# A change to a kernel

A Trainium2 kernel in raw Bass. Each change is traced through the code before it is run; then its result is given, and at the end why.

## The inputs

From the reference program:

~~~python
D_MODEL = 1024
BATCH = 1
SEQ = 512
DEPTH = 1
CHUNK = 64
N_LEFT_CHUNKS = 8
BAND = (N_LEFT_CHUNKS + 1) * CHUNK
ATT_HEADS = 8
ATT_HEAD_DIM = 64
D_ATT = ATT_HEADS * ATT_HEAD_DIM
D_CONV = D_MODEL // 2
CONV_WIDTH = 3
MAX_REL = 128
N_REL = 2 * MAX_REL + 1
EPS = 1e-6
NEG_BIG = -1e30
IN_SIZES = (D_ATT, D_ATT, D_ATT, D_ATT, D_CONV, D_CONV, D_CONV, D_CONV, D_MODEL, D_MODEL)
IN_COLS = sum(IN_SIZES)
IN_SPLITS = tuple(int(s) for s in np.cumsum(IN_SIZES)[:-1])
DEPTH_2 = 2
HEAD_DIM = 128
N_HEADS_A = 4
A_WIDTH = N_HEADS_A * HEAD_DIM
IDX_HEADS = 8
IDX_DIM = 64
IDX_TOPK_MAX = 256
N_HEADS_B = 4
GLA_DK = 64
GLA_DV = 128
GLA_GATE_RANK = 16
GLA_TAU = 16.0
B_WIDTH = N_HEADS_B * GLA_DV
N_HEADS_C = 8
C_WIDTH = N_HEADS_C * HEAD_DIM
SB_QBLOCK = 128
ROPE_THETA = 500000.0
ROPE_FRACTION = 4
D_FF = 4 * D_MODEL
N_EVEN = (DEPTH_2 + 1) // 2
N_ODD = DEPTH_2 // 2
AB_PROJ = sum(AB_SIZES)
_drawn_inputs = setup_inputs
def setup_inputs(seed=0):
    out = dict(first_inputs(seed))
    for name, value in second_inputs(seed + 1).items():
        if name != "x":
            out[name + "_2"] = value
    return out
def setup_inputs(seed=0):
    import zlib
    import numpy as np
    out = dict(_drawn_inputs(seed))
    spreads = {}
    factors = {'rel_bias': 4.642,
     'conv_b': 4.54,
     'gq_a_2': 8.0,
     'gk_a_2': 8.0,
     'b_gate_2': 2.978,
     'g_gla_2': 6.639,
     'gq_c_2': 8.0,
     'gk_c_2': 8.0}
    for name, (base, spread) in spreads.items():
        noise = np.random.default_rng([zlib.crc32(name.encode()), seed]).standard_normal(out[name].shape)
        drawn = base * np.exp(spread * noise) if base else spread * noise
        out[name] = __import__('jax').numpy.asarray(drawn.astype(out[name].dtype))
    for name, factor in factors.items():
        out[name] = (out[name] * factor).astype(out[name].dtype)
    return out
~~~

## The kernel

This version passes the check below. Parts that the changes do not touch are left out, as marked.

~~~python
from contextlib import ExitStack
import numpy as np
import concourse.bass as bass
from concourse import mybir
P = 128
S = 512
D = 1024
KC = D // P
NT = S // P
TW = 256
CH = 64
NCH = S // CH
EPS = 1e-6
NEG = -1e30
INVALID = -3.0e38
TAKEN = -3.4e38
TOPK = 128
F = mybir.dt.float32
R = mybir.dt.float32r
# ... lines 20 to 26 stand in the diff
_t = _b = 0
for _n, _i, _nt, _nb in STAGES:
    TILE0[_n], BLOCK0[_n] = _t, _b
    _t += _i * _nt
    _b += _i * _nb
N_TILES = _t + _t % 2
PER = {n: (nt, nb) for n, _, nt, nb in STAGES}
(G_NORM, G_FINAL, G_MIX0, G_FFN0, G_MIX1, G_FFN1) = range(0, 48, 8)
CW0, CW1, CW2, CB = 48, 52, 56, 60
GQA, GKA, GGLA, GQC, GKC, BGATE, NPAR = 64, 65, 66, 67, 68, 69, 71
C_ID, C_P, C_GM, NSMALL = 0, 128, 256, 384
C_SN = C_GM
OFF = [0, 128, 384, 768]
CBANK = [0, 0, 1, 2]
COFF = [0, 128, 0, 0]
TOFF = [0, 512, 896, 1152]
TBANK = [0, 1, 2, 2]
TBOFF = [0, 0, 0, 256]
class Step:
    def __init__(self, name, i):
        self.i, (self.nt, self.nb) = i, PER[name]
        self.t0, self.b0 = TILE0[name], BLOCK0[name]
        if isinstance(i, int):
            self.t0, self.b0, self.i = self.t0 + i * self.nt, self.b0 + i * self.nb, None
    def _at(self, base, per):
        return base if self.i is None else self.i * per + base
    def tile(self, k):
        return self._at(self.t0 + k, self.nt)
    def slot(self, k):
        return (self.t0 + k) % 2
    def tile_use(self, k):
        assert self.i is None or self.nt % 2 == 0
        return self._at((self.t0 + k) // 2, self.nt // 2)
    def bank(self, k):
        return (self.b0 + k) % 2
    def block_use(self, k):
        return self._at((self.b0 + k) // 2, self.nb // 2)
class Tally:
    def __init__(self, eng, sem):
        self.eng, self.sem, self.done, self.k, self.i, self.per = eng, sem, 0, 0, None, 0
# ... lines 67 to 70 left out
        self.done, self.i, self.k = self.done + n * self.per, None, 0
    def step(self, ins):
        ins.then_inc(self.sem, 1)
        if self.i is None:
            self.done += 1
            self.eng.wait_ge(self.sem, self.done)
        else:
            self.k += 1
            self.eng.wait_ge(self.sem, self.i * self.per + (self.done + self.k))
def build(nc, xT, wst, par_d, wg_d, rb_d, small_d, swap_d, tab_d, out):
    with ExitStack() as ctx:
        def sb(name, shape, dt=F):
            return ctx.enter_context(nc.sbuf_tensor(name, shape, dt))
        def sem(name):
            return ctx.enter_context(nc.semaphore(name))
        raw = [sb(f"raw{s}", [P, KC, TW]) for s in range(2)]
        wh = [sb(f"wh{s}", [P, KC, TW], R) for s in range(2)]
        wl = [sb(f"wl{s}", [P, KC, TW], R) for s in range(2)]
        h = sb("h", [P, KC, S])
        nh = sb("nh", [P, KC, S], R)
        nl = sb("nl", [P, KC, S], R)
        ch = sb("ch", [P, KC, S], R)
        cl = sb("cl", [P, KC, S], R)
        mh, ml, oh, ol = ch, cl, nh, nl
        wide = sb("wide", [P, 16, S])
        tmp = sb("tmp", [P, 8, S])
# ... lines 97 to 99 left out
        sq = sb("sq", [P, 2, S])
# ... lines 101 to 111 left out
        iw = sb("iw", [P, NT, 8])
        top8 = sb("top8", [P, 3, 8])
        ps = {b: ctx.enter_context(nc.psum_tensor(f"ps_{b}", [P, S], F))
              for b in ("G0", "G1", "C0", "C1", "C2", "AV", "ST", "SX")}
        ident = small[:, C_ID:C_ID + P]
        bias = tabs[:].rearrange("p a n -> p (a n)").rearrange("p (h n) -> p h n", h=8)
        nmax, ssum, rsum, eps_c, one_r = cols[:, 0:4], cols[:, 4:8], cols[:, 8:12], cols[:, 12:13], cols[:, 13:14]
        gq_scaled = cols[:, 14:15]
        rt = cols[:, 24:28]
        gain2 = sb("gain2", [P, KC])
        acc = [fb[:, n, :] for n in range(2)]
        far_eps = wide[:, 7, :]
        bfar = cols[:, 16:24]
# ... lines 125 to 130 stand in the diff
        consts_set, dve_set = sem("consts_set"), sem("dve_set")
        pool_step = sem("pool_step")
        dve_step, act_step = sem("dve_step"), sem("act_step")
        tanh_set, v_set = sem("tanh_set"), sem("v_set")
        s_max, s_exp, s_rec, p_ready = sem("s_max"), sem("s_exp"), sem("s_rec"), sem("p_ready")
        cat_lo, y_lo, hid_sq, hid_hi, hid_lo = (sem(n) for n in ("cat_lo", "y_lo", "hid_sq", "hid_hi", "hid_lo"))
        h_final = sem("h_final")
        sq_ready, sq_added, sq_used, acc_set = (sem(n) for n in ("sq_ready", "sq_added", "sq_used", "acc_set"))
        masks_set = sem("masks_set")
        r_set, carried = sem("r_set"), sem("carried")
        st_x, st_y, st_applied = sem("st_x"), sem("st_y"), sem("st_applied")
        n_f, n_hi, n_lo = sem("n_f"), sem("n_hi"), sem("n_lo")
        tables_in = sem("tables_in")
        rope_x, rope_c, rope_out, x_set = sem("rope_x"), sem("rope_c"), sem("rope_out"), sem("x_set")
        idx_acc = sem("idx_acc")
        g_log, g_scan, g_exp, g_prod, g_silu = (sem(n) for n in ("g_log", "g_scan", "g_exp", "g_prod", "g_silu"))
        sp_log, a_ready = sem("sp_log"), sem("a_ready")
        ob_lo = sem("ob_lo")
        stored = sem("stored")
        def passed(eng, sem_, n):
            eng.wait_ge(sem_, n + 1)
        use, count = {}, {}
        def book(bank, key):
            use[key] = (bank, count.get(bank, 0))
            count[bank] = count.get(bank, 0) + 1
        def book_scores(hd):
            for b in range(3):
                book(f"C{b}", ("score", hd, b))
        def book_turns(hd):
            for b in range(3):
                book(f"C{b}", ("turn", hd, b))
        MIX = (("C0", "C1", "C2"), ("ST", "SX", "AV"))
# ... lines 163 to 171 stand in the diff
                    assert b == "ST" or count.get(b, 0) == mix_use(i, b, n)
                    book(b, ("mix", i, b, n))
        book("AV", ("sum2",))
        book("AV", ("rt", 2))
        for r in range(5):
            book("SX", ("perm", r))
        book("SX", ("iw",))
        for p in range(2):
            book("SX", ("gate", p))
            for n in (range(16) if p == 0 else ()):
                book(f"C{n % 3}", ("idx", n))
            book("C0", ("turnk", p))
            if p == 0:
                for n in range(16, 20):
                    book(f"C{n % 3}", ("idx", n))
            book("C1", ("state", p, 0))
            book("C2", ("state", p, 1))
# ... lines 189 to 209 left out
        def settled(eng, key):
            b, n = use[key]
            passed(eng, moved[b], n + 1)
        def stands(eng, st, k):
            passed(eng, moved[f"G{st.bank(k)}"], st.block_use(k) + 1)
        def ready(eng, key):
            b, n = use[key]
            passed(eng, done[b], n + 1)
        def release(ins, key):
            ins.then_inc(moved[use[key][0]], 1)
        def bank_of(key):
            return ps[use[key][0]]
        def state_bank(p, c):
            return ("state", p, c // 4 + 2 * (c % 2)), c // 2 % 2 * 256
        STAT, SQ = {}, {}
        nst = nsq = 0
        for key in ([("norm", 0), ("norm", 2), ("norm", 1)] + [("gla", p, j) for p in range(2) for j in range(2)]
                    + [("qk", n) for n in range(8)] + [("norm", 3), ("norm", 4)]
                    + [("qk", n) for n in range(8, 24)] + [("norm", 5)]):
            STAT[key], SQ[key] = nst, nsq
            nst += 1
            nsq += {("norm", 2): 2 * KC, ("norm", 1): 0}.get(key, KC if key[0] == "norm" else 1)
        LO_OF = {0: 0, 2: 2, 3: 3, 4: 4, 5: 5}
        ADD_OF = {0: 0, 2: 8, 3: 24, 4: 32, 5: 40}
        GAIN = [par[:, b:b + KC] for b in (G_NORM, G_FINAL)] + [gain2] + [par[:, b:b + KC] for b in (G_FFN0, G_MIX1, G_FFN1)]
        tabA = (tabs[:, 0, :], tabs[:, 1, :])
        tabI = (tabs[:, 2, :], tabs[:, 3, :])
        HALVES = (((0, 0, 384), (1, 384, 384)), ((2, 768, 512),))
        def values_of(g):
            n = 3 if g % 2 else 12
            return wide[:, n:n + 2, :].rearrange("p a n -> p (a n)").rearrange("p (t n) -> p t n", t=NT)
        block = ctx.enter_context(nc.Block())
        @block.sync
        def _(sp):
            def load(slot, tile):
# ... lines 245 to 255 stand in the diff
            with nc.allow_non_contiguous_dma(reason="eight words to each partition"):
                sp.dma_start(bfar, far).then_inc(loaded, 16)
            HALF = TILE0["join1"] // 2
            def pair(i):
                for s in range(2):
                    sp.wait_ge(w_lo, i * 2 + (s - 1))
                    load(s, bass.ds(i * 2 + s, 1))
            with sp.Fori(1, HALF + 1) as i:
                pair(i)
            sp.wait_ge(s_max, 32)
            sp.dma_start(tabs[:], tab_d.rearrange("a p n -> p a n")).then_inc(tables_in, 16)
            passed(sp, done["C2"], mix_use(4, "C2", 0))
            sp.dma_start(wg[32:48, :], wg_d).then_inc(tables_in, 16)
            GLA_END = (TILE0["dsa"] + 1) // 2 + 1
            with sp.Fori(HALF + 1, GLA_END) as i:
                pair(i)
            ready(sp, ("gout", 1, 1))
            sp.dma_start(tabs[:, 0:2, :], tab_d[0:2].rearrange("a p n -> p a n")).then_inc(tables_in, 16)
            sp.dma_start(small[:, C_P:C_P + 2 * P], swap_d).then_inc(tables_in, 16)
            with sp.Fori(GLA_END, N_TILES // 2) as i:
                pair(i)
            for k in range(KC):
                stands(sp, Step("ffn1", 3), 8 + k)
                sp.dma_start(out[k * P:(k + 1) * P, :], h[:, k, :]).then_inc(stored, 16)
            sp.wait_ge(stored, 16 * KC)
        @block.tensor
        def _(pe):
            mm = nc.tensor.matmul
            booked = {}
            def take(key):
                b, n = use[key]
                assert booked.get(b, 0) == n, (key, booked.get(b, 0), n)
                booked[b] = n + 1
                passed(pe, moved[b], n)
            def take_block(st, k):
                passed(pe, moved[f"G{st.bank(k)}"], st.block_use(k))
                return ps[f"G{st.bank(k)}"]
            def give_block(ins, st, k):
                ins.then_inc(done[f"G{st.bank(k)}"], 1)
            def need_tile(st, k):
                pe.wait_ge(w_lo, st.tile(k) + 1)
            def three(o, ah, al, bh, bl, first, last):
                mm(o, ah, bh, start=first, stop=False)
                mm(o, ah, bl, start=False, stop=False)
                return mm(o, al, bh, start=False, stop=last)
            def project(st, k, tile, col, xh, xl, chunks=range(KC), xoff=0, each=None, end=False):
                o = take_block(st, k)
                s = st.slot(tile)
                chunks = list(chunks)
                for c in chunks:
                    if each is not None:
                        each(c)
                    last = three(o[:], wh[s][:, c, col:col + P], wl[s][:, c, col:col + P],
                                 xh[:, c - xoff, :], xl[:, c - xoff, :], c == chunks[0], c == chunks[-1])
                give_block(last, st, k)
            def project_some(st, k, xh, xl, chunks, first, last):
                o = take_block(st, k) if first else ps[f"G{st.bank(k)}"]
                s, col = st.slot(k // 2), k % 2 * P
                for c in chunks:
                    ins = three(o[:], wh[s][:, c, col:col + P], wl[s][:, c, col:col + P], xh[:, c, :], xl[:, c, :],
# ... lines 316 to 318 left out
            def project_v(st, k, tile, half, xh=mh, xl=ml, each=None):
                o = take_block(st, k)
                s = st.slot(tile)
                for a in range(2):
                    t = 2 * half + a
                    for c in range(KC):
                        if each is not None:
                            each(KC * a + c)
                        last = three(o[:, a * TW:(a + 1) * TW], xh[:, c, t * P:(t + 1) * P],
                                     xl[:, c, t * P:(t + 1) * P], wh[s][:, c, :],
                                     wl[s][:, c, :], c == 0, c == KC - 1)
                give_block(last, st, k)
            def norm_stat(n):
                pe.wait_ge(sq_added, ADD_OF[n] + (2 * KC if n == 2 else KC))
                if n == 2:
                    take(("sum2",))
                    mm(ps["AV"][:], ones[:], acc[1], start=True, stop=True).then_inc(done["AV"], 1)
                    pe.sem_inc(sq_used, 1)
                if n:
                    pe.wait_ge(st_applied, STAT[("norm", n)])
                mm(ps["ST"][:], ones[:], acc[0], start=True, stop=True).then_inc(sq_used, 1)
            def token_scales(n, r, at):
                take(("rt", n))
                pe.wait_ge(r_set, at)
                for t in range(NT):
                    last = mm(bank_of(("rt", n))[:, t:t + 1], r[:, t * P:(t + 1) * P], ones[:, 0:1] if n == 0 else ident[:, 0:1], start=True, stop=True)
                last.then_inc(done[use[("rt", n)][0]], 1)
            def head_stat(key):
                q = SQ[key]
                pe.wait_ge(st_applied, STAT[key])
                pe.wait_ge(sq_ready, q + 1)
                mm(ps["ST"][:], ones[:], sq[:, q % 2, :], start=True, stop=True).then_inc(sq_used, 1)
            def scores(hd, q, k, rows):
# ... lines 352 to 354 left out
                for t in range(NT):
# ... lines 356 to 361 left out
                    if t:
                        last.then_inc(done[f"C{CBANK[t]}"], 1)
            def turns(hd, need):
                for b in range(3):
                    take(("turn", hd, b))
                for j in range(NT):
                    for t in range(j, NT):
                        if j == 0:
                            need(t)
                        last = nc.tensor.transpose(
                            ps[f"C{TBANK[j]}"][:, TBOFF[j] + (t - j) * P:TBOFF[j] + (t - j + 1) * P],
                            Sb[:, OFF[t] + j * P:OFF[t] + (j + 1) * P], ident)
                    if j != 2:
                        last.then_inc(done[f"C{TBANK[j]}"], 1)
            def weigh(v, rows, turned):
                for j in range(NT):
                    passed(pe, moved[f"C{TBANK[j]}"], turned(TBANK[j]))
                    last = mm(ps["AV"][rows, j * P:S], v(j), PT[:, TOFF[j]:TOFF[j] + (NT - j) * P],
                              start=j == 0, stop=j == NT - 1)
                return last
# ... lines 382 to 404 stand in the diff
                    if k % 2 == 0:
                        need_tile(st, k // 2)
                    project(st, k, k // 2, k % 2 * P, nh, nl)
            pe.wait_ge(loaded, 16 * 3)
            pe.wait_ge(st_applied, 1)
            with pe.Fori(0, 4) as i:
                st = Step("mix1", i)
                qs, ks = tmp[:, 0, :], tmp[:, 1, :]
                def block_(k):
                    if k % 2 == 0:
                        need_tile(st, k // 2)
                    project(st, k, k // 2, k % 2 * P, nh, nl)
                def sc():
                    stands(pe, st, 0)
                    stands(pe, st, 1)
# ... lines 420 to 422 left out
                    for t in range(NT):
                        w = (t + 1) * P
                        for a in range(2):
                            rows, b = slice(64 * a, 64 * a + 64), MIX[a][CBANK[t]]
                            ins = mm(ps[b][:, COFF[t]:COFF[t] + w], qs[rows, t * P:(t + 1) * P], ks[rows, 0:w],
                                     start=True, stop=True)
                            if t:
                                ins.then_inc(done[b], 1)
                def tr(a):
                    for b in MIX[a]:
                        passed(pe, moved[b], mix_use(i, b, 1))
                    for j in range(NT):
                        b = MIX[a][TBANK[j]]
                        for t in range(j, NT):
                            if j == 0:
                                pe.wait_ge(p_ready, i * 8 + (4 * a + t + 1))
                            ins = nc.tensor.transpose(ps[b][:, TBOFF[j] + (t - j) * P:TBOFF[j] + (t - j + 1) * P],
                                                      MIX_Sb[a][:, OFF[t] + j * P:OFF[t] + (j + 1) * P], ident)
                        if j != 2:
                            ins.then_inc(done[b], 1)
                def av():
                    passed(pe, moved["AV"], mix_use(i, "AV", 2))
                    pe.wait_ge(v_set, i * 2 + 2)
                    for j in range(NT):
                        for a in range(2):
                            b = MIX[a][TBANK[j]]
                            passed(pe, moved[b], mix_use(i, b, 2))
                            ins = mm(ps["AV"][64 * a:64 * a + 64, j * P:S], tmp[:, 2, j * P + 64 * a:j * P + 64 * a + 64],
                                     MIX_PT[a][:, TOFF[j]:TOFF[j] + (NT - j) * P], start=j == 0, stop=j == NT - 1)
                    ins.then_inc(done["AV"], 1)
# ... lines 453 to 474 left out
            def out_projection(name, xh, xl, need, chunks=range(KC)):
                with pe.Fori(0, 2) as i:
                    st = Step(name, i)
                    for t in range(2):
                        need_tile(st, t)
                        for c in range(2):
                            project(st, 2 * t + c, t, c * P, xh, xl, chunks,
                                    each=need if c == t == 0 else None)
            out_projection("out1", nh, nl, lambda c: pe.wait_ge(y_lo, c + 1))
            def fed_by(n):
                def each(c):
# ... lines 486 to 516 left out
            for p in range(2):
# ... lines 518 to 523 left out
                            last = nc.tensor.transpose(ps["SX"][:, t * 8:t * 8 + 8],
                                                       wide[0:8, 15, t * P:(t + 1) * P], ident[0:8, 0:8])
# ... lines 526 to 548 left out
                            last = nc.tensor.transpose(ps["C0"][:, t * P:(t + 1) * P], kd[:, t * P:(t + 1) * P], ident)
# ... lines 550 to 579 left out
                for a in range(2):
# ... lines 581 to 586 left out
                    for t in range(NT):
                        last = mm(o[:, t * P:(t + 1) * P], vg[:, t, a * P:(a + 1) * P],
                                  PT[:, a * S + t * P:a * S + (t + 1) * P], start=t == 0, stop=False,
                                  skip_group_check=True)
                    for c in range(1, NCH):
                        last = mm(o[:, c * CH:(c + 1) * CH],
                                  states[rows, (c - 1) * 256 + a * P:(c - 1) * 256 + (a + 1) * P],
                                  qe[rows, c * CH:(c + 1) * CH], start=False, stop=c == NCH - 1,
                                  skip_group_check=True)
# ... lines 596 to 733 left out
        def _(act):
            A = nc.scalar.activation
            chain = Tally(act, act_step)
            def split(st, k, kb=None):
                kb = 2 * k if kb is None else kb
                s = st.slot(k + 1)
                act.wait_ge(raw_full[s], st.tile_use(k + 1) * 16 + 16)
                passed(act, done["G1"], st.block_use(kb))
                A(wh[s][:], raw[s][:], ACT.Copy).then_inc(w_hi, 1)
            def ready_block(st, k):
                passed(act, done[f"G{st.bank(k)}"], st.block_use(k) + 1)
                return ps[f"G{st.bank(k)}"]
            def copy_out(dst, st, k, scale=1.0, src=lambda o: o[:]):
                o = ready_block(st, k)
                A(dst, src(o), ACT.Copy, scale=scale).then_inc(moved[f"G{st.bank(k)}"], 1)
            def square(key, src):
                q, m = SQ[key], STAT[key]
                after_norm = [k for k in STAT if STAT[k] == m - 1][0][0] == "norm"
                act.wait_ge(sq_used, m if after_norm else m - 1)
                A(sq[:, q % 2, :], src, ACT.Square).then_inc(sq_ready, 1)
            def rsqrt(key):
                act.wait_ge(st_x, STAT[key] + 1)
                chain.step(A(tmp[:, 5, :], tmp[:, 7, :], ACT.Ln))
                chain.step(A(tmp[:, 5, :], tmp[:, 5, :], ACT.Exp, scale=-0.5))
                A(tmp[:, 6, :], tmp[:, 5, :], ACT.Square).then_inc(st_y, 1)
# ... lines 759 to 762 left out
            def feed(n, c, odd):
                if not isinstance(c, int):
                    act.sem_inc(carried, 1)
                A(chunk(mh, c), chunk(h, c), ACT.Copy, scale=col_at(GAIN[n], c)).then_inc(n_hi, 1)
                for a in range(2 if n == 2 else 1):
                    j, b = (c * 2 + a, a) if n == 2 else (c, odd)
                    act.wait_ge(sq_added, j + (ADD_OF[n] - 1))
                    if not isinstance(c, int):
                        act.sem_inc(carried, 1)
                    A(sq[:, (SQ[("norm", n)] + b) % 2, :], chunk(h, c), ACT.Square,
                      scale=col_at(GAIN[1], c) if a else 1.0).then_inc(sq_ready, 1)
            def exp_scores(hh, at):
                for t in range(NT):
                    act.wait_ge(s_max, at(t))
                    w = (t + 1) * P
                    A(Sb[:, OFF[t]:OFF[t] + w], Sb[:, OFF[t]:OFF[t] + w], ACT.Exp, bias=nmax[:, t:t + 1],
                      accum_out=ssum[:, t:t + 1]).then_inc(s_exp, 1)
            def turned_out(at):
                for b, (lo, w) in enumerate(((0, 512), (512, 384), (896, 384))):
                    passed(act, done[f"C{b}"], at(b))
                    A(PT[:, lo:lo + w], ps[f"C{b}"][:, 0:w], ACT.Copy).then_inc(moved[f"C{b}"], 1)
            def functions(table):
# ... lines 785 to 825 stand in the diff
                    if k % 2 == 0:
                        split(st, k // 2)
                    tanh_half(wide[:, bass.ds(i * 4 + k, 1), :].rearrange("p a n -> p (a n)"), st, k).then_inc(
                        moved[f"G{st.bank(k)}"], 1)
            with act.Fori(0, 4) as i:
                st = Step("mix1", i)
                def gate(k):
                    tanh_half(wide[:, bass.ds(i * 2 + (8 + k - 6), 1), :].rearrange("p a n -> p (a n)"), st, k).then_inc(
                        moved[f"G{st.bank(k)}"], 1)
                def exponentials(a):
                    for t in range(NT):
                        act.wait_ge(s_max, i * 8 + (4 * a + t + 1))
                        x = MIX_Sb[a][:, OFF[t]:OFF[t] + (t + 1) * P]
                        A(x, x, ACT.Exp, bias=MIX_MAX[a][:, t:t + 1], accum_out=MIX_SUM[a][:, t:t + 1]).then_inc(s_exp, 1)
                def turned(a):
                    for b, (lo, w) in zip(MIX[a], ((0, 512), (512, 384), (896, 384))):
                        passed(act, done[b], mix_use(i, b, 2))
                        A(MIX_PT[a][:, lo:lo + w], ps[b][:, 0:w], ACT.Copy).then_inc(moved[b], 1)
# ... lines 844 to 850 left out
                tanh_half(tmp[:, 6, :], st, 5).then_inc(tanh_set, 1)
# ... lines 852 to 861 left out
            def out_projection(name, n):
                act.wait_ge(sq_used, STAT[("norm", n)])
# ... lines 864 to 879 left out
            def values_out(dst, st, k, half):
# ... lines 881 to 884 left out
                last.then_inc(moved[f"G{st.bank(k)}"], 1)
            def index_relu(n):
# ... lines 887 to 891 left out
                A(sq[:, n % 2, 0:w], bank_of(("idx", n))[:, 0:w], ACT.Relu, scale=0.125).then_inc(
# ... lines 893 to 895 left out
            for p in range(2):
# ... lines 897 to 902 left out
                A(tmp[:, 2, :], ps["SX"][:], ACT.Identity, bias=par[:, BGATE + p:BGATE + p + 1]).then_inc(moved["SX"], 1)
# ... lines 904 to 946 left out
            def attention_group(name, g, hd, prev, qk0, soft):
# ... lines 948 to 966 left out
                def exponential(hh):
                    if not soft:
                        for banks in HALVES:
# ... lines 970 to 972 left out
                            A(x, x, ACT.Exp).then_inc(a_ready, 1)
# ... lines 974 to 1016 left out
            def mlp(name, hid0, key, n):
                def part(i, first=False, last=False):
                    st = Step(name, i)
                    for k in range(8):
# ... lines 1021 to 1025 left out
                        A(oh[:, k, :], tmp[:, k % 2, :], ACT.Square).then_inc(hid_hi, 1)
# ... lines 1027 to 1035 left out
                if n:
                    act.wait_ge(sq_used, STAT[("norm", n)])
                part(3, last=n is not None)
            mlp("ffn0", 0, ("norm", 3), 4)
# ... lines 1040 to 1042 left out
            out_projection("outc", 5)
            mlp("ffn1", 32, ("norm", 5), None)
        @block.gpsimd
        def _(pool):
            g = nc.gpsimd
            g.memset(ones[:], 1.0).then_inc(consts_set, 1)
            def add_squares(n, c, odd):
                for a in range(2 if n == 2 else 1):
                    j, b = (c * 2 + a, a) if n == 2 else (c, odd)
                    pool.wait_ge(sq_ready, j + (SQ[("norm", n)] + 1))
# ... lines 1053 to 1069 stand in the diff
                pool.wait_ge(s_rec, rec_at)
                pool.sem_inc(pool_step, 1)
                for t in range(NT):
# ... lines 1073 to 1080 stand in the diff
                    g.tensor_copy(tmp[:, 2 + a, :], wide[:, bass.ds(i * 2 + (8 + a), 1), :].rearrange(
                        "p a n -> p (a n)")).then_inc(v_set, 1)
                for a in range(2):
                    pool.wait_ge(s_rec, i * 2 + (a + 1))
                    pool.sem_inc(pool_step, 1)
                    for t in range(NT):
                        x = MIX_Sb[a][:, OFF[t]:OFF[t] + (t + 1) * P]
                        g.tensor_scalar(x, x, MIX_REC[a][:, t:t + 1], 1.0, ALU.mult, ALU.mult).then_inc(p_ready, 1)
            def rope_cos(r, cos, dst):
                if r < 5:
                    stands(pool, Step("index", 0), r)
# ... lines 1092 to 1106 left out
            def split(st, k):
                s = st.slot(k + 1)
                pool.wait_ge(w_hi, st.tile(k + 1) + 1)
                pool.wait_ge(w_lo, st.tile(k + 1))
                g.tensor_tensor(wl[s][:], raw[s][:], wh[s][:].bitcast(F), ALU.subtract).then_inc(w_lo, 1)
# ... lines 1112 to 1159 left out
        def _(dve):
# ... lines 1161 to 1163 left out
            def split(st, k, kb=None):
                s = st.slot(k + 1)
                dve.wait_ge(w_hi, st.tile(k + 1) + 1)
                v.tensor_tensor(wl[s][:], raw[s][:], wh[s][:].bitcast(F), ALU.subtract).then_inc(w_lo, 1)
            def ready_block(st, k):
                passed(dve, done[f"G{st.bank(k)}"], st.block_use(k) + 1)
                return ps[f"G{st.bank(k)}"][:]
            def moved_block(ins, st, k):
                ins.then_inc(moved[f"G{st.bank(k)}"], 1)
                stands(dve, st, k)
            def moved_use(ins, key):
                ins.then_inc(moved[use[key][0]], 1)
                settled(dve, key)
            def parts(hi, lo, x, sem_):
                step(v.tensor_copy(hi, x))
                v.tensor_tensor(lo, x, hi.bitcast(F), ALU.subtract).then_inc(sem_, 1)
            stt, ts, tt = v.scalar_tensor_tensor, v.tensor_scalar, v.tensor_tensor
            def newton(key, y):
                dve.wait_ge(st_y, STAT[key] + 1)
                step(stt(out=tmp[:, 6, :], in0=tmp[:, 6, :], scalar=-0.5, in1=tmp[:, 7, :], op0=ALU.mult, op1=ALU.mult))
                return stt(out=y, in0=tmp[:, 6, :], scalar=1.5, in1=tmp[:, 5, :], op0=ALU.add, op1=ALU.mult)
            def mean_square(key, n, eps=None):
                dve.wait_ge(sq_used, STAT[key] + 1)
# ... lines 1187 to 1200 left out
            def low(n, c):
                dve.wait_ge(n_hi, c + (8 * LO_OF[n] + 1))
                stt(out=chunk(ml, c), in0=chunk(h, c), scalar=col_at(GAIN[n], c), in1=chunk(mh, c).bitcast(F),
                    op0=ALU.mult, op1=ALU.subtract).then_inc(n_lo, 1)
            def maxima(at):
                for t in range(NT):
                    v.tensor_reduce(nmax[:, t:t + 1], Sb[:, OFF[t]:OFF[t] + (t + 1) * P], AX, ALU.max,
                                    negate=True).then_inc(s_max, 1)
                dve.wait_ge(s_exp, at)
                v.reciprocal(rsum, ssum).then_inc(s_rec, 1)
            for b in ps:
                dve.sem_inc(moved[b], 1)
            step(v.memset(eps_c, EPS))
            step(v.memset(extra[:], 0.0))
# ... lines 1215 to 1227 stand in the diff
            moved_use(ts(rt, bank_of(("rt", 0))[:, 0:4], 1.0 / P, None, ALU.mult), ("rt", 0))
            def scaled(c):
                stt(out=tmp[:, c % 2, :], in0=h[:, c, :], scalar=par[:, G_NORM + c:G_NORM + c + 1], in1=tmp[:, 5, :],
                    op0=ALU.mult, op1=ALU.mult).then_inc(n_f, 1)
            scaled(0)
            scaled(1)
            for c in range(KC):
                dve.wait_ge(n_hi, KC + c + 1)
                tt(nl[:, c, :], tmp[:, c % 2, :], nh[:, c, :].bitcast(F), ALU.subtract).then_inc(n_lo, 1)
# ... lines 1237 to 1252 stand in the diff
                st = Step("gates", i)
                for t in range(2):
                    split(st, t)
            with dve.Fori(0, 4) as i:
                st = Step("mix1", i)
                chain.loop(i, 8)
                conv, th = tmp[:, 5, :], tmp[:, 6, :]
                up = extra
                def col(base):
                    return par[:, bass.ds(i + base, 1)]
                def dyn(t_, base):
                    return t_[:, bass.ds(i + base, 1), :].rearrange("p a n -> p (a n)")
                def biased(a):
# ... lines 1266 to 1273 left out
                    stt(out=Sb[:, 128:384], in0=ps[b0][:, 128:384], scalar=0.125, in1=near(0, 256),
                        op0=ALU.mult, op1=ALU.add).then_inc(moved[b0], 1)
                    passed(dve, done[b1], mix_use(i, b1, 1))
                    ts(Sb[:, 384:512], ps[b1][:, 0:128], 0.125, far, ALU.mult, ALU.add)
                    stt(out=Sb[:, 512:768], in0=ps[b1][:, 128:384], scalar=0.125, in1=near(0, 256),
                        op0=ALU.mult, op1=ALU.add).then_inc(moved[b1], 1)
                    passed(dve, done[b2], mix_use(i, b2, 1))
                    ts(Sb[:, 768:1024], ps[b2][:, 0:256], 0.125, far, ALU.mult, ALU.add)
                    stt(out=Sb[:, 1024:1280], in0=ps[b2][:, 256:512], scalar=0.125, in1=near(0, 256),
                        op0=ALU.mult, op1=ALU.add).then_inc(moved[b2], 1)
# ... lines 1284 to 1306 left out
                dve.wait_ge(tanh_set, i + 5)
# ... lines 1308 to 1311 left out
                tt(dyn(cl, 4), fb[:, 1, :], dyn(ch, 4).bitcast(F), ALU.subtract).then_inc(cat_lo, 1)
# ... lines 1313 to 1318 left out
                dve.sem_inc(moved["AV"], 1)
            chain.end(4)
            with dve.Fori(0, 2) as i:
                st = Step("join1", i)
                chain.loop(i, 8)
                for t in range(2):
                    split(st, t)
                    for c in range(2):
# ... lines 1327 to 1330 left out
                        stt(out=fb[:, 0, :], in0=at(wide, 8), scalar=1.0, in1=ready_block(st, k),
                            op0=ALU.add, op1=ALU.mult).then_inc(moved[f"G{st.bank(k)}"], 1)
# ... lines 1333 to 1359 left out
            def rope_add(r, sin, cos_part, dst):
# ... lines 1361 to 1363 left out
                ins = tt(dst, tmp[:, 4, :], cos_part, ALU.add)
# ... lines 1365 to 1380 left out
                    dve.sem_inc(moved["AV"], 1)
# ... lines 1382 to 1389 left out
                    moved_use(v.tensor_copy(rt, ps["AV"][:, 0:4]), ("rt", 2))
# ... lines 1391 to 1401 left out
            def index_add(n):
# ... lines 1403 to 1405 left out
                acc = idx[:, OFF[t]:OFF[t] + w]
                wcol = iw[:, t, hh:hh + 1]
                if hh == 0:
                    ins = ts(acc, sq[:, n % 2, 0:w], wcol, None, ALU.mult)
                else:
                    ins = stt(out=acc, in0=sq[:, n % 2, 0:w], scalar=wcol, in1=acc, op0=ALU.mult, op1=ALU.add)
# ... lines 1412 to 1441 left out
            for p in range(2):
# ... lines 1443 to 1454 left out
                for k in range(6):
# ... lines 1456 to 1474 left out
                    if k == 4:
                        for c in range(NCH - 1):
# ... lines 1477 to 1480 left out
                            if c == 0:
                                ins = v.tensor_copy(new, inc)
                            else:
                                ins = stt(out=new, in0=states[:, (c - 1) * 256:c * 256],
# ... lines 1485 to 1506 left out
            def attention_group(name, g, hd, prev, rope, qk0, soft):
                st = Step(name, g)
                def apply(n):
                    y = rsqrt(("qk", qk0 + n), P, wide[:, 0, :] if soft else far_eps,
                              lambda: choose(0, 1, 1))
                    if soft:
                        gain = par[:, GKA:GKA + 1] if n % 2 else par[:, GQA:GQA + 1]
                        dst, sem_ = tmp[:, 2 + (rope + n) % 2, :], rope_x
                    else:
                        gain = par[:, GKC:GKC + 1] if n % 2 else gq_scaled
                        dst, sem_ = wide[:, 8 + n, :], x_set
# ... lines 1518 to 1527 left out
                def weights(hh):
                    if soft:
                        for t in range(NT):
# ... lines 1531 to 1533 left out
                            ins = stt(out=Sb[:, OFF[t]:OFF[t] + w], in0=bank_of(key)[:, COFF[t]:COFF[t] + w],
# ... lines 1535 to 1579 left out
                    moved_use(v.tensor_copy(rt, ps["AV"][:, 0:4]), ("rt", 4))
# ... lines 1581 to 1698 left out
def rotary(head):
    rot = head // 4
    half = rot // 2
# ... lines 1702 to 1739 left out
~~~

## The check

Each version is built for the chip and then run in the instruction-level simulator with its race detector on. The run must end, and the outputs must be finite and agree with the reference within bounds. A version can fail by a data race, a semaphore race, a deadlock, NaN or inf, wrong values, a read of memory that it has not written, or a refusal by the build. The simulator fills memory that was never written with NaN and refuses most reads of bytes that still belong to an earlier tile. The race detector takes semaphore waits and drains, with what follows from them, as order. Queue order serves between TensorE's matmuls and transposes, except in the row-tile case below; on another engine it does not order a compute instruction's write after an earlier compute instruction's read, whatever the distance. It also counts as data races, when nothing orders them, two engines on one PSUM bank and 32-partition quadrant, reads included; two matmuls from different row tiles of one tiling mode into one bank and quadrant; and two Pool instructions in which different Q7 cores both read or both write the same 16 partitions, the cores being counted from each operand's start partition. A wait on an engine's compute instruction covers its earlier compute instructions. Most reads of SBUF or PSUM bytes last written under another tensor's name are refused, padding included.

## Change 1, to the kernel above

~~~diff
--- before.py
+++ after.py
@@ -20,7 +20,7 @@
 ALU = mybir.AluOpType
 ACT = mybir.ActivationFunctionType
 AX = mybir.AxisListType.X
-STAGES = [("values", 1, 4, 8), ("gates", 2, 2, 4), ("mix1", 4, 4, 8), ("join1", 2, 2, 8), ("out1", 2, 2, 4),
+STAGES = [("values", 1, 4, 6), ("gates", 2, 2, 4), ("mix1", 4, 4, 8), ("join1", 2, 2, 8), ("out1", 2, 2, 4),
           ("index", 1, 3, 6), ("gla", 2, 3, 6), ("dsa", 2, 3, 6), ("outab", 2, 2, 4),
           ("ffn0", 4, 8, 16), ("stick", 4, 3, 6), ("outc", 2, 2, 4), ("ffn1", 4, 8, 16)]
 TILE0, BLOCK0 = {}, {}
@@ -125,6 +125,7 @@
         loaded, par_in = sem("loaded"), sem("par_in")
         h_in = [sem(f"h_in{k}") for k in range(KC)]
         raw_full = [sem(f"raw_full{s}") for s in range(2)]
+        raw_half, half_hi, half_lo = sem("raw_half"), sem("half_hi"), sem("half_lo")
         w_hi, w_lo = sem("w_hi"), sem("w_lo")
         done = {b: sem(f"done_{b}") for b in ps}
         moved = {b: sem(f"moved_{b}") for b in ps}
@@ -163,9 +164,11 @@
         MIX_Sb, MIX_PT = (Sb, SbB), (PT, PTB)
         MIX_MAX, MIX_SUM, MIX_REC = (nmax, cols[:, 32:36]), (ssum, cols[:, 36:40]), (rsum, cols[:, 40:44])
         def mix_use(i, bank, n):
-            return i * (3 if bank == "AV" else 2) + (n + (bank == "SX"))
+            return i * (3 if bank == "AV" else 2) + (n + (bank in ("C0", "C1", "SX")))
         IDX = [(t, hh) for t in (1, 2, 3) for hh in range(8)]
         book("SX", ("rt", 0))
+        for half in range(2):
+            book(f"C{half}", ("v", half))
         for i in range(4):
             for b in MIX[0] + MIX[1]:
                 for n in range(3 if b == "AV" else 2):
@@ -245,11 +248,19 @@
                 sp.dma_start(raw[slot][:].rearrange("p k n -> p (k n)"),
                              wst[tile].rearrange("a p n -> (a p) n") if not isinstance(tile, int)
                              else wst[tile]).then_inc(raw_full[slot], 16)
+            def load_half(s, a):
+                sem_ = raw_full[s] if a else raw_half
+                w = KC * TW // 2
+                sp.dma_start(raw[s][:, a * KC // 2:(a + 1) * KC // 2, :].rearrange("p k n -> p (k n)"),
+                             wst[s][:, a * w:(a + 1) * w]).then_inc(sem_, 16)
+            load_half(0, 0)
             sp.dma_start(par[:], par_d).then_inc(par_in, 16)
-            load(0, 0)
             for k in range(KC):
+                if k == 2:
+                    load_half(0, 1)
                 sp.dma_start(h[:, k, :], xT[k * P:(k + 1) * P, :]).then_inc(h_in[k], 16)
-            load(1, 1)
+            load_half(1, 0)
+            load_half(1, 1)
             sp.dma_start(small[:], small_d).then_inc(loaded, 16)
             sp.dma_start(bias, rb_d.rearrange("h p n -> p h n")).then_inc(loaded, 16)
             far = rb_d[:, P - 1:P, 0:1].rearrange("h a b -> (a b) h").to_broadcast([P, 8])
@@ -382,23 +393,44 @@
             for b in ps:
                 pe.sem_inc(done[b], 1)
             pe.wait_ge(consts_set, 1)
-            def started(n):
-                if n < KC:
-                    pe.wait_ge(n_lo, n + 1)
-                if n == KC:
-                    norm_stat(0)
-            def scales_between(n):
-                if n == KC + 4:
-                    token_scales(0, tmp[:, 5, :], 1)
             st = Step("values", 0)
-            for k in range(8):
+            o = [take_block(st, k) for k in range(2)]
+            for c in range(KC):
+                if c == 0:
+                    pe.wait_ge(half_lo, 1)
+                if c == KC // 2:
+                    need_tile(st, 0)
+                pe.wait_ge(n_lo, c + 1)
+                for t in range(NT):
+                    x, w = slice(t * P, (t + 1) * P), slice(t % 2 * TW, (t % 2 + 1) * TW)
+                    first = c == 0 and t % 2 == 0
+                    mm(o[t // 2][:, w], mh[:, c, x], wh[0][:, c, :], start=first, stop=False, skip_group_check=True)
+                    mm(o[t // 2][:, w], mh[:, c, x], wl[0][:, c, :], start=False, stop=False, skip_group_check=True)
+                    ins = mm(o[t // 2][:, w], ml[:, c, x], wh[0][:, c, :], start=False, stop=c == KC - 1,
+                             skip_group_check=True)
+                    if c == KC - 1 and t % 2:
+                        give_block(ins, st, t // 2)
+            norm_stat(0)
+            for half in range(2):
+                take(("v", half))
+                o = bank_of(("v", half))
+                for a in range(2):
+                    t = 2 * half + a
+                    for c in range(KC):
+                        if half == a == 0 and c == 0:
+                            pe.wait_ge(half_lo, 2)
+                        if half == a == 0 and c == KC // 2:
+                            need_tile(st, 1)
+                        if half == 0 and a == 1 and c == KC // 2:
+                            token_scales(0, tmp[:, 5, :], 1)
+                        ins = three(o[:, a * TW:(a + 1) * TW], mh[:, c, t * P:(t + 1) * P], ml[:, c, t * P:(t + 1) * P],
+                                    wh[1][:, c, :], wl[1][:, c, :], c == 0, c == KC - 1)
+                ins.then_inc(done[f"C{half}"], 1)
+            for k in range(2, 6):
                 if k % 2 == 0:
-                    need_tile(st, k // 2)
-                if k < 4:
-                    project_v(st, k, k // 2, k % 2, each={0: started, 1: scales_between}.get(k))
-                else:
-                    project(st, k, k // 2, k % 2 * P, nh, nl,
-                            each=(lambda c: pe.wait_ge(n_lo, KC + c + 1)) if k == 4 else None)
+                    need_tile(st, k // 2 + 1)
+                project(st, k, k // 2 + 1, k % 2 * P, nh, nl,
+                        each=(lambda c: pe.wait_ge(n_lo, KC + c + 1)) if k == 2 else None)
             with pe.Fori(0, 2) as i:
                 st = Step("gates", i)
                 for k in range(4):
@@ -785,41 +817,62 @@
                 nc.scalar.preload_act_table_set(table)
             LOG, TANH = "natural_log_exp_and_others", "exp_and_others"
             functions(LOG)
-            act.wait_ge(raw_full[0], 16)
-            A(wh[0][:], raw[0][:], ACT.Copy).then_inc(w_hi, 1)
-            act.wait_ge(par_in, 16)
-            for c in range(KC):
-                act.wait_ge(h_in[c], 16)
-                A(mh[:, c, :], h[:, c, :], ACT.Copy, scale=GAIN[0][:, c:c + 1]).then_inc(n_hi, 1)
+            def first_half(s):
+                act.wait_ge(raw_half, 16 * s + 16)
+                A(wh[s][:, 0:KC // 2, :], raw[s][:, 0:KC // 2, :], ACT.Copy).then_inc(half_hi, 1)
+            def second_half(s):
+                act.wait_ge(raw_full[s], 16)
+                A(wh[s][:, KC // 2:KC, :], raw[s][:, KC // 2:KC, :], ACT.Copy).then_inc(w_hi, 1)
+            def first_square(c):
                 if c >= 2:
                     act.wait_ge(sq_added, c - 1)
                 A(sq[:, c % 2, :], h[:, c, :], ACT.Square).then_inc(sq_ready, 1)
+            first_half(0)
+            act.wait_ge(par_in, 16)
+            for c in range(KC):
+                if c == 3:
+                    second_half(0)
+                act.wait_ge(h_in[c], 16)
+                A(mh[:, c, :], h[:, c, :], ACT.Copy, scale=GAIN[0][:, c:c + 1]).then_inc(n_hi, 1)
+                if c:
+                    first_square(c - 1)
+            first_square(KC - 1)
+            first_half(1)
+            second_half(1)
             st = Step("values", 0)
-            split(st, 0)
             rsqrt(("norm", 0))
             functions(TANH)
             def tanh_half(dst, st, k):
                 return A(dst, ready_block(st, k)[:], ACT.Tanh, scale=0.5)
-            for k in range(8):
-                if k and k % 2 == 0:
-                    split(st, k // 2)
-                if k == 0:
-                    settled(act, ("rt", 0))
-                if k < 4:
-                    o = ready_block(st, k)
-                    j, half = 8 + k // 2 * 4, k % 2
-                    for a in range(2):
-                        t = 2 * half + a
-                        last = A(wide[:, j:j + 4:2, t * P:(t + 1) * P],
-                                 o[:, a * TW:(a + 1) * TW].rearrange("p (j n) -> p j n", j=2), ACT.Copy,
-                                 scale=rt[:, t:t + 1])
-                    last.then_inc(moved[f"G{st.bank(k)}"], 1)
-                else:
-                    tanh_half(tmp[:, 5 + k % 2, :], st, k).then_inc(tanh_set, 1)
-                if 1 <= k < 4:
-                    for c in ((0, 1, 2, 3), (4, 5), (6, 7))[k - 1]:
-                        act.wait_ge(n_f, c + 1)
-                        A(nh[:, c, :], tmp[:, c % 2, :], ACT.Copy).then_inc(n_hi, 1)
+            def normalised(*chunks):
+                for c in chunks:
+                    act.wait_ge(n_f, c + 1)
+                    A(nh[:, c, :], tmp[:, c % 2, :], ACT.Copy).then_inc(n_hi, 1)
+            def token_values(j, half, o):
+                for a in range(2):
+                    t = 2 * half + a
+                    ins = A(wide[:, j:j + 4:2, t * P:(t + 1) * P],
+                            o[:, a * TW:(a + 1) * TW].rearrange("p (j n) -> p j n", j=2), ACT.Copy,
+                            scale=rt[:, t:t + 1])
+                return ins
+            split(st, 1, 2)
+            settled(act, ("rt", 0))
+            for k in range(2):
+                token_values(8, k, ready_block(st, k)).then_inc(moved[f"G{k}"], 1)
+                normalised(*((0, 1), (2, 3))[k])
+            normalised(4, 5)
+            for half in range(2):
+                ready(act, ("v", half))
+                token_values(12, half, ps[f"C{half}"]).then_inc(moved[f"C{half}"], 1)
+                normalised(6 + half)
+            passed(act, done["C1"], 1)
+            s2 = st.slot(3)
+            act.wait_ge(raw_full[s2], st.tile_use(3) * 16 + 16)
+            A(wh[s2][:], raw[s2][:], ACT.Copy).then_inc(w_hi, 1)
+            for k in range(2, 6):
+                if k == 4:
+                    split(st, 3, 4)
+                tanh_half(tmp[:, 5 + k % 2, :], st, k).then_inc(tanh_set, 1)
             with act.Fori(0, 2) as i:
                 st = Step("gates", i)
                 for k in range(4):
@@ -1053,17 +1106,10 @@
                     pool.wait_ge(sq_added, j + (ADD_OF[n] - (1 if n == 2 else 0)))
                     g.tensor_tensor(acc[a], acc[a], sq[:, (SQ[("norm", n)] + b) % 2, :], ALU.add).then_inc(sq_added, 1)
             def clear(n):
-                if n:
-                    pool.wait_ge(sq_used, STAT[("norm", n)])
+                pool.wait_ge(sq_used, STAT[("norm", n)])
                 for a in range(2 if n == 2 else 1):
                     g.memset(acc[a], 0.0).then_inc(acc_set, 1)
-                pool.wait_ge(acc_set, {0: 1, 2: 3, 3: 4, 4: 5, 5: 6}[n])
-            clear(0)
-            for c in range(KC):
-                if c:
-                    pool.wait_ge(sq_added, c)
-                pool.wait_ge(sq_ready, c + 1)
-                g.tensor_tensor(acc[0], acc[0], sq[:, c % 2, :], ALU.add).then_inc(sq_added, 1)
+                pool.wait_ge(acc_set, {2: 2, 3: 3, 4: 4, 5: 5}[n])
             pool.wait_ge(loaded, 16 * 3)
             g.memset(bias[0:64, :, 192:256], NEG).then_inc(consts_set, 1)
             def normalise(rec_at):
@@ -1073,8 +1119,8 @@
                     w = (t + 1) * P
                     g.tensor_scalar(Sb[:, OFF[t]:OFF[t] + w], Sb[:, OFF[t]:OFF[t] + w], rsum[:, t:t + 1], 1.0,
                                     ALU.mult, ALU.mult).then_inc(p_ready, 1)
-            stands(pool, Step("values", 0), 6)
-            stands(pool, Step("values", 0), 7)
+            stands(pool, Step("values", 0), 4)
+            stands(pool, Step("values", 0), 5)
             with pool.Fori(0, 4) as i:
                 passed(pool, moved["AV"], mix_use(i, "AV", 0))
                 for a in range(2):
@@ -1215,13 +1261,34 @@
             dve.wait_ge(par_in, 16)
             tt(gain2[:], par[:, G_FINAL:G_FINAL + KC], par[:, G_MIX0:G_MIX0 + KC], ALU.mult).then_inc(dve_set, 1)
             dve.wait_ge(dve_set, 1)
-            dve.wait_ge(w_hi, 1)
-            tt(wl[0][:], raw[0][:], wh[0][:].bitcast(F), ALU.subtract).then_inc(w_lo, 1)
+            def first_half(s):
+                x = slice(0, KC // 2)
+                dve.wait_ge(half_hi, s + 1)
+                tt(wl[s][:, x, :], raw[s][:, x, :], wh[s][:, x, :].bitcast(F), ALU.subtract).then_inc(half_lo, 1)
+            def second_half(s):
+                x = slice(KC // 2, KC)
+                dve.wait_ge(w_hi, s + 1)
+                tt(wl[s][:, x, :], raw[s][:, x, :], wh[s][:, x, :].bitcast(F), ALU.subtract).then_inc(w_lo, 1)
+            def first_sum(c):
+                dve.wait_ge(sq_ready, c + 1)
+                if c > 1:
+                    dve.wait_ge(sq_added, c)
+                tt(acc[0], acc[0] if c > 1 else sq[:, 0, :], sq[:, c % 2, :], ALU.add).then_inc(sq_added, 1)
+            first_half(0)
             for c in range(KC):
+                if c == 3:
+                    second_half(0)
                 low(0, c)
+                if c > 2:
+                    first_sum(c - 2)
+                if c == 1:
+                    dve.sem_inc(sq_added, 1)
+            for c in range(KC - 2, KC):
+                first_sum(c)
+            first_half(1)
             st = Step("values", 0)
-            split(st, 0)
             mean_square(("norm", 0), D).then_inc(st_x, 1)
+            second_half(1)
             newton(("norm", 0), tmp[:, 5, :]).then_inc(r_set, 1)
             dve.wait_ge(r_set, 1)
             ready(dve, ("rt", 0))
@@ -1237,16 +1304,16 @@
                 if c < KC - 2:
                     dve.wait_ge(n_lo, KC + c + 1)
                     scaled(c + 2)
-                if c == 3:
+                if c == 5:
                     split(st, 1)
             applied()
-            for k in range(3, 8):
-                if k % 2 == 0:
-                    split(st, k // 2)
-                if k >= 4:
-                    dve.wait_ge(tanh_set, k - 3)
-                    moved_block(stt(out=wide[:, 2 * k + 1, :], in0=tmp[:, 5 + k % 2, :], scalar=1.0,
-                                    in1=ready_block(st, k), op0=ALU.add, op1=ALU.mult), st, k)
+            split(st, 2)
+            for k in range(2, 6):
+                if k == 4:
+                    split(st, 3)
+                dve.wait_ge(tanh_set, k - 1)
+                moved_block(stt(out=wide[:, 2 * k + 5, :], in0=tmp[:, 5 + k % 2, :], scalar=1.0,
+                                in1=ready_block(st, k), op0=ALU.add, op1=ALU.mult), st, k)
             dve.wait_ge(consts_set, 2)
             dve.wait_ge(loaded, 16 * 3)
             with dve.Fori(0, 2) as i:
~~~

### Trace

1. Hunks in order.
- STAGES: "values" goes from 8 blocks to 6, shifting BLOCK0 of later stages by 2.
- New semaphores raw_half, half_hi, half_lo.
- mix_use gains +1 for C0 and C1; ("v", 0) and ("v", 1) are booked there.
- SP: tiles 0 and 1 are loaded in halves, on raw_half and raw_full.
- PE: tile 0 accumulates chunk by chunk into G0/G1, tile 1 goes to C0/C1, gates take blocks 2 to 5.
- ACT: halves of wh, squares moved one chunk later, token_values, normalised.
- Pool: clear(0) and the eight additions are removed; acc_set constants drop by one; block waits become 4 and 5.
- DVE: halves of wl, first_sum with a bare `sem_inc(sq_added, 1)`, reordered splits, gate loop 2..5.

2. Do the block counts stay consistent? The shift is 2, so bank(k) parity is kept and block_use drops by one on both banks for every later stage. Blocks 0 to 5 give G0 three uses and G1 three uses, and "gates" starts at b0 = 6, use 3. Pool's last values blocks become 4 and 5. The old wide rows were 2k+1 for k = 4..7, that is 9, 11, 13, 15; now 2k+5 for k = 2..5 gives the same rows. Closed.

3. Do C0 and C1 agree? Each has one "v" use first, so mix_use(0, "C0", 0) = 1, and `assert b == "ST" or count.get(b, 0) == mix_use(i, b, n)` enforces it. SP's wait on C2 has no offset and C2 has no new use. Closed.

4. Is wh[1] overwritten too early? Tile 3 has slot 1; ACT runs `passed(act, done["C1"], 1)`, which waits for 2: the bare base increment plus ("v", 1). That matmul is the last reader of tile 1. For tile 2, `split(st, 1, 2)` waits for done["G1"] ≥ block_use(2) + 1 = 2, the end of block 1, whose matmul at c = 7, t = 3 is the last on tile 0. Both orders hold.

5. Are the interleaved groups in G0 and G1 legal? For t = 0 `first` is true at c = 0 and clears the bank's bits; t = 1 uses start=False on other columns with clear bits, so it overwrites and sets them. t = 2 and 3 do the same in G1. This is the idiom the Trainium skill gives in its PSUM page for two groups in one bank. Closed.

6. What does raw_half order? `load_half(0, 0)` and `load_half(1, 0)` both add 16 to raw_half. Between them SP issues par, eight h chunks and the other half of tile 0, with no wait. ACT's first wait is `act.wait_ge(raw_half, 16 * s + 16)`, 16 for s = 0. Both loads can be in flight, and the Trainium skill's DMA page says that completion increments of two DMAs sharing a semaphore can mix, so that 16 is reached before the first has landed. Nothing printed holds back the second load. This is a real weakness of the semaphore kind. It bites only if part of the later load completes before the first half, with some 2 MiB of h issued in between.

7. Who replaces Pool's additions? The old code had a memset and eight adds, each adding one to sq_added. Now DVE has first_sum(1) to first_sum(7), seven increments, plus `if c == 1: dve.sem_inc(sq_added, 1)`. The total is 8, which is what norm_stat(0) and ADD_OF[2] = 8 expect. acc[0] is written first by first_sum(1), from `sq[:, 0, :]` and `sq[:, 1, :]`, so no unwritten read. The count closes; the moment of the bare increment is left to check.

8. Trips of the two loops by hand.
- ACT c = 0: mh[0]. c = 1: mh[1], first_square(0) into sq[0]. c = 2: mh[2], first_square(1) into sq[1]. c = 3: second_half(0), mh[3], first_square(2) into sq[0], after `act.wait_ge(sq_added, c - 1)`, that is ≥ 1.
- DVE c = 0: low(0, 0). c = 1: low(0, 1), then the bare increment makes sq_added 1. c = 2: low(0, 2) only, since `c > 2` is false. c = 3: second_half(0), low(0, 3), then first_sum(1), which waits for sq_ready ≥ 2 and reads sq[0] and sq[1].

9. Does anything order first_square(2)'s write of sq[0] after first_sum(1)'s read of it? The only guard is sq_added ≥ 1, met by the bare increment two chunks before first_sum(1) is issued. That increment stands for "square 0 has been added", but square 0 is added only inside first_sum(1). The opposite order does not hold either: first_sum(1) waits for sq_ready ≥ 2, while first_square(2) makes it 3. DVE's low(0, 3) waits for n_hi ≥ 4, which is mh[3], issued just before first_square(2) on ACT. So the ACT write and the DVE read become runnable at about the same moment, with no wait between them. ACT can start the square while DVE is still in low(0, 3), so sum 1 would probably see square 2 in place of square 0.

10. Is this limited to one trip? first_square(3) waits for sq_added ≥ 2, which is first_sum(1) finished, so sq[1] is safe. first_square(4) waits for 3, first_sum(2) finished, the reader of square 2. The last, first_square(7), waits for 6, first_sum(5). Only `first_square(2)` is unguarded.

11. Remaining places. Could PE hang at `pe.wait_ge(half_lo, 2)`? DVE's first_half(1) needs half_hi 2, which ACT gives after first_square(7), whose waits are met by first_sum(5). r_set comes after second_half(1), which needs w_hi 2, given by ACT before rsqrt. No cycle. clear(2) makes two memsets and waits for 2, clear(3) for 3: consistent. tmp[:, 5] is first overwritten by tanh for k = 2, after a block whose matmuls wait for n_lo up to 16, so after every scaled() read.

12. Weighing. Two faults stand. The shared raw_half can be met by different increments, but depends on how the two loads finish. The sq[0] conflict between ACT's first_square(2) and DVE's first_sum(1) has no ordering edge on any schedule, and it falls early, around the third chunk of h. The forecast is a data race on sq, with the semaphore race on raw_half as the close alternative and wrong values behind both.

Verdict before the run: it fails with a data race (chance of passing: 4 in 100).

### Result

The version failed with a semaphore race.

~~~text
SemaphoreRace: SP (I-63) increments semaphore 112:raw_half from 16 to 32 and is not ordered after Activation (I-6816)'s wait for it >= 16, which can be met by SP (I-52) (incremented it to 16) and also by this update: on hardware the wait may pass after either.
~~~

## Trying a fix

Step 6 found this: SP (I-63), `load_half(1, 0)`, can help raw_half reach the 16 awaited by Activation (I-6816) for SP (I-52). Each slot needs its own semaphore. Step 9's unguarded sq[0] overwrite also needs `sq_added` ≥ 2, the bare increment plus `first_sum(1)`.

~~~diff
--- before.py
+++ after.py
@@ -126,5 +126,6 @@
         h_in = [sem(f"h_in{k}") for k in range(KC)]
         raw_full = [sem(f"raw_full{s}") for s in range(2)]
-        raw_half, half_hi, half_lo = sem("raw_half"), sem("half_hi"), sem("half_lo")
+        raw_half = [sem(f"raw_half{s}") for s in range(2)]
+        half_hi, half_lo = sem("half_hi"), sem("half_lo")
         w_hi, w_lo = sem("w_hi"), sem("w_lo")
         done = {b: sem(f"done_{b}") for b in ps}
@@ -250,5 +251,5 @@
                              else wst[tile]).then_inc(raw_full[slot], 16)
             def load_half(s, a):
-                sem_ = raw_full[s] if a else raw_half
+                sem_ = raw_full[s] if a else raw_half[s]
                 w = KC * TW // 2
                 sp.dma_start(raw[s][:, a * KC // 2:(a + 1) * KC // 2, :].rearrange("p k n -> p (k n)"),
@@ -819,5 +820,5 @@
             functions(LOG)
             def first_half(s):
-                act.wait_ge(raw_half, 16 * s + 16)
+                act.wait_ge(raw_half[s], 16)
                 A(wh[s][:, 0:KC // 2, :], raw[s][:, 0:KC // 2, :], ACT.Copy).then_inc(half_hi, 1)
             def second_half(s):
@@ -826,5 +827,5 @@
             def first_square(c):
                 if c >= 2:
-                    act.wait_ge(sq_added, c - 1)
+                    act.wait_ge(sq_added, max(c - 1, 2))
                 A(sq[:, c % 2, :], h[:, c, :], ACT.Square).then_inc(sq_ready, 1)
             first_half(0)
~~~

Each `raw_half` semaphore now receives one load's 16, so no other increment can meet its wait. `first_square(2)` now follows `first_sum(1)`; that sum needs only squares 0 and 1 and `low(0, 3)`, whose mh[3] ACT issues before the new wait, so no cycle forms. Later waits keep their counts. One more semaphore is used. The remaining risk is a fault in left-out lines, such as the C0 and C1 counts in "mix1". Chance of passing: 85 in 100.

The patched version passed the check.

The run confirms the two mends together; neither was tested alone, nor was the version run on a chip. The patch cures both hazards. ACT's third square can no longer overlap DVE's first sum, an order the shared buffer requires. "needs only squares 0 and 1 and `low(0, 3)`" is false: DVE runs `second_half(0)` first, whose w_hi ACT also issues before the new wait. An `sp.wait_ge(raw_half, 16)` before `load_half(1, 0)` would also order the loads in the version with the one shared `raw_half`, so a semaphore for each slot is one cure and not the only one.

## Why change 1 failed

An increment that a wait did not count is safe when ordered after the wait, or after the increments that it counted. The second half load had neither order: DMAs spread over up to 16 engines, and nothing orders them across engines. Before the change each whole-tile load had its slot's `raw_full`.

The hazard is real on a chip: the Trainium skill's DMA page says that each engine adds its own +1, and that two DMAs in flight on one semaphore can fill the count before the first has landed. With about 2 MiB of h in between, it needs a large skew between engines; stale data was not shown.

For the squares, a count frees a buffer only if its last reader has finished. Pool's old first addition gave the 1 after reading square 0; the bare increment gave it before any read.

The trace in hindsight. Step 6 found the pair and quoted the wait, but its last sentence, that the weakness "bites only if part of the later load completes before the first half", is false for the check, which reports a missing order whatever completes first. Step 12 went wrong in ranking this fault lower because it "depends on how the two loads finish". That weighs chip timing. Step 6 had already shown that nothing held the second load back, so this fault too stood on every schedule.

The second fault, in steps 8 to 10, recounts correctly, but no run reported it: the failing run named one error, and the patched version already waits for 2 at `first_square(2)`, which takes both the bare increment and `first_sum(1)`. Step 9's "probably see square 2" is unproven, and it omits `second_half(0)`, which DVE also runs before that sum.

To carry over. When a load is split and two DMAs add to one semaphore, look for an edge that keeps the later DMA behind the wait for the first one's count, or behind the first DMA's completion; if there is none, that wait is a semaphore race however much traffic lies between them.
